# A change to a kernel

A Trainium2 kernel in raw Bass. Each change is traced through the code before it is run; then its result is given, and at the end why.

## The inputs

From the reference program:

~~~python
D_MODEL = 1024
BATCH = 1
SEQ = 256
DEPTH = 2
CONV_CH = D_MODEL // 2
CONV_WIDTH = 31
SB_HEADS = 8
SB_HEAD_DIM = 64
SB_WIDTH = SB_HEADS * SB_HEAD_DIM
Q_BLOCK = 128
EV_IN = 2 * CONV_CH + 3 * SB_WIDTH
EV_OUT_IN = CONV_CH + SB_WIDTH
LRU_WIDTH = D_MODEL
LRU_BLOCKS = 8
LRU_BLOCK_SIZE = LRU_WIDTH // LRU_BLOCKS
LRU_CONV_WIDTH = 4
LRU_C = 8.0
N_GROUPS = 4
EXPERTS_PER_GROUP = 4
N_EXPERTS = N_GROUPS * EXPERTS_PER_GROUP
TOP_K = 2
GROUP_SCORE_K = 2
D_FF_EXPERT = 512
MOE_BLOCK = 128
N_EVEN = (DEPTH + 1) // 2
N_ODD = DEPTH // 2
EPS = 1e-6
HEAD_DIM = 64
D_ATTN = 512
N_ATTN_HEADS = D_ATTN // HEAD_DIM
D_SGU = 512
N_SGU_GROUPS = 4
SGU_GROUP_DIM = D_SGU // N_SGU_GROUPS
CHUNK = 128
D_MIX = D_ATTN + D_SGU
D_IN = 3 * D_ATTN + 2 * D_SGU
D_FF = 2816
DILATED_PATTERNS = ((128, 1), (512, 4), (2048, 16))
ROPE_THETA = 500000.0
ROPE_DIM = HEAD_DIM // 4
NEG_INF = -1e30
_first_inputs = second_inputs
_narrow_inputs = second_inputs
_drawn_inputs = setup_inputs
def setup_inputs(seed=0):
    out = dict(first_inputs(seed))
    for name, value in second_inputs(seed + 1).items():
        if name != "x":
            out[name + "_2"] = value
    return out
def setup_inputs(seed=0):
    import zlib
    import numpy as np
    out = dict(_drawn_inputs(seed))
    spreads = {}
    factors = {'od_rg_b': 8.0, 'od_ig_b': 3.741}
    for name, (base, spread) in spreads.items():
        noise = np.random.default_rng([zlib.crc32(name.encode()), seed]).standard_normal(out[name].shape)
        drawn = base * np.exp(spread * noise) if base else spread * noise
        out[name] = __import__('jax').numpy.asarray(drawn.astype(out[name].dtype))
    for name, factor in factors.items():
        out[name] = (out[name] * factor).astype(out[name].dtype)
    return out
~~~

## The kernel

This version passes the check below. Parts that the changes do not touch are left out, as marked.

~~~python
from contextlib import ExitStack
import numpy as np
import concourse.bass as bass
from concourse import mybir
F32 = mybir.dt.float32
F32R = mybir.dt.float32r
ALU = mybir.AluOpType
ACT = mybir.ActivationFunctionType
X = mybir.AxisListType.X
T = 256
D = 1024
KC = D // 128
NE = 16
# ... lines 14 to 24 left out
SHAPES = {
    "x": (1, T, D), "c": (1, D), "mod_w": (2, D, 6 * D), "mod_b": (2, 6 * D),
# ... lines 27 to 39 left out
def constants():
    p = np.arange(128)[:, None]
    f = np.arange(128)[None, :]
    out = {
        "ident": p == f,
# ... lines 45 to 49 left out
        "below": p < f,
        "iota": np.broadcast_to(f, (128, 128)),
        "negdiag": np.where(p < f, 0.0, NEG),
# ... lines 53 to 63 left out
    out["sin"] = np.sin(ang.astype(np.float32))
    i = np.arange(4)[:, None]
    j = np.arange(4)[None, :]
    out["first"] = np.broadcast_to((j < i).astype(np.float32).reshape(1, 16), (128, 16))
# ... lines 68 to 74 stand in the diff
        kg = min(GRAN // n, rows // 128)
        for r in range(0, rows // 128, kg):
            plan.append(((name, idx, r * 128, c0), split, kg, n))
    def by_rows(name, idx, r0, k):
        kg = min(2, k)
        for r in range(0, k, kg):
            plan.append(((name, idx, r0 + r * 128, 0), True, kg, D))
# ... lines 82 to 87 stand in the diff
    def parts(name, order):
        for r in order:
            for half in range(2):
                plan.append(((name, (0,), r, half * 512), True, 4, 512))
    def square(name, idx, c0=0, n=2):
        for half in range(n):
            by_cols(name, idx, D, c0 + half * 512, 512)
    def feed(groups):
        for i, g in enumerate(groups):
            (w1, w3, c0, n), _ = g
            by_cols(*w1, D, c0, n)
            by_cols(*w3, D, c0, n)
# ... lines 100 to 102 left out
    def moe(l):
        for p in range(NP):
            a, b = PAIRS[p]
            by_cols("ex_w1", (l, a), D, 0, 512)
# ... lines 107 to 109 left out
            by_cols("ex_w3", (l, a), D, 0, 512)
            by_cols("ex_w1", (l, b), D, 0, 512)
            by_cols("ex_w3", (l, b), D, 0, 512)
# ... lines 113 to 117 left out
    def odd():
        stage = [(l, v, half) for l, v in MODS[3] for half in range(2)]
        def mod_piece(q, r):
            l, v, half = stage[q - 16]
            plan.append((("mod_w", (l,), 512 * r, v * D + half * 512), False, 4, 512))
        def mod_two(q):
            mod_piece(q, 0)
            mod_piece(q, 1)
        def x(c0, r):
            plan.append((("od_in_w", (0,), 512 * r, c0), True, 4, 512))
        def out(r, half):
            plan.append((("od_out_w", (0,), r, half * 512), True, 4, 512))
        for q in FIRST_MODS:
            mod_two(q)
# ... lines 132 to 137 left out
        mod_two(19)
# ... lines 139 to 141 left out
        mod_two(20)
        x(512, 1)
        mod_two(21)
        out(0, 0)
        out(0, 1)
        out(512, 0)
        out(512, 1)
        for q in LAST_MODS:
# ... lines 150 to 160 stand in the diff
    for l in range(2):
        ffn(l, "ffn1")
        for half in (0, 1, 4, 2, 3):
            by_cols("w_in_2", (l,), D, half * 512, 512)
# ... lines 165 to 169 left out
SHARED = {
    "start_pe": {"cond_T": 1, "rows_T": 4},
    "start_dve": {"identr": 1, "cond": 2, "cols": 4},
    "pads": {"even_pad": 1, "odd_pad": 1},
# ... lines 174 to 180 stand in the diff
         for i, name in enumerate(counts)}
class Weights:
    def __init__(self):
        self.plan = weight_plan()
        self.where = {p[0]: i for i, p in enumerate(self.plan)}
        self.split = [i for i, p in enumerate(self.plan) if p[1]]
        self.nth = {i: m for m, i in enumerate(self.split)}
        self.landed, n = [], [0] * NSLOT
        for i, p in enumerate(self.plan):
            n[i % NSLOT] += 32 if p[0][0] == "gates" else 16
            self.landed.append(n[i % NSLOT])
        self.ahead = self.look_ahead()
# ... lines 193 to 202 left out
MOD_ORDER = sum(MODS, ())
MOD_HALVES = [(l, v, half) for l, v in MOD_ORDER for half in range(2)]
GATES = [q for q, (l, v, half) in enumerate(MOD_HALVES) if v in (2, 5)]
def mod_bank(q):
    if q < 4:
# ... lines 208 to 214 stand in the diff
    return 4 + q % 2 if MOD_HALVES[q][1] == 5 else mod_bank(q)
def norm_bank(j, n):
    return n if j < 2 else 4 + n
class Own:
    def __init__(self, e, sem):
        self.e, self.sem, self.n = e, sem, 0
    def did(self, ins):
        ins.then_inc(self.sem, 1)
        self.n += 1
        return self.n
    def see(self, n=None):
        if n is None:
            n = self.n
        if n > 0:
            self.e.wait_ge(self.sem, n)
def bc(ap, n, axis=1):
    a = ap.unsqueeze(axis)
    shape = list(a.shape)
    shape[axis] = n
    return a.to_broadcast(shape)
# ... lines 235 to 238 left out
def mm(e, o, l, r, start, stop):
    return e.matmul(o, l, r, start=start, stop=stop, skip_group_check=True)
def mm3(e, o, L, R, start, stop):
    mm(e, o, L[0], R[0], start, False)
    mm(e, o, L[0], R[1], False, False)
    return mm(e, o, L[1], R[0], False, stop)
def program(nc, A, out):
    ctx = ExitStack()
    with ctx:
        base = [(nc.sbuf_base + 63) // 64 * 64]
        def sb(name, *shape, dt=F32, at=None):
            where = base[0] if at is None else at
            t = nc.alloc_sbuf_tensor_at(name, [128, *shape], dt, offset=where)
            if at is None:
                base[0] += (4 * int(np.prod(shape)) + 63) // 64 * 64
            return t
        sems = {}
        def S(name):
            name = PLACE.get(name, (name,))[0]
            if name not in sems:
                sems[name] = ctx.enter_context(nc.semaphore("s_" + name))
            return sems[name]
        def V(name, n):
            return S(name), PLACE.get(name, (name, 0))[1] + n
        W = Weights()
        plan = W.plan
        consts = {n: a.shape[1] for n, a in constants().items()}
        cst = sb("cst", sum(consts.values()))
        C, at = {}, 0
        for n, w in consts.items():
            C[n] = cst[:, at:at + w]
            at += w
        ident, ones, eps = C["ident"], C["ones"], C["eps"]
# ... lines 272 to 275 left out
        uT = [sb(f"uT{i}", 2, 4, T, dt=F32R, at=at + 8192 * n) for n, i in enumerate("hl")]
# ... lines 277 to 308 left out
        banks = [ctx.enter_context(nc.psum_tensor(f"bank{i}", [128, 512], F32)) for i in range(8)]
# ... lines 310 to 350 left out
        qT, kT = region(5248, 4, T), region(6272, 4, T)
        L = region(7296, 6, 512)
# ... lines 353 to 385 left out
        def diag(ap, j):
            if j == 2:
                return ap.rearrange("p (m q) -> p m q", q=128)
            return ap.rearrange("p (m n q) -> p m n q", m=2, q=128)[:, :, 0, :]
        def off(ap):
            return ap.rearrange("p (m n q) -> p m n q", m=2, q=128)[:, :, 1, :]
# ... lines 392 to 434 left out
        def sync_program(e):
# ... lines 436 to 440 left out
            for i, (key, is_split, k, n) in enumerate(plan):
                if i == W.where["ev_in_w", (0,), 0, 0] + 5:
                    for dst, src in ((qkg[:, 0, :], A["ev_q_g"][0, :]), (qkg[:, 1, :], A["ev_k_g"][0, :]), (rb[:, :], A["router_b"])):
                        e.dma_start(dst, src.partition_broadcast(128)).then_inc(S("bc"), 16)
                    e.dma_start(rw[:, :, :], A["router_w"].rearrange("(k p) n -> p k n", p=128)).then_inc(S("bc"), 16)
                    e.dma_start(cst[:, 273:], A["constants"][:, 273:]).then_inc(S("bc"), 16)
# ... lines 447 to 500 left out
        def act_split(e, ahead, i, less=0):
# ... lines 502 to 504 left out
        def act_only(e, ahead, i):
            for j in ahead.through(i):
                if j in W.nth:
                    act_round(e, j)
# ... lines 509 to 514 left out
        def dve_split(e, ahead, i, less=0):
# ... lines 516 to 522 left out
        def mod_copy(e, q, copy):
            e.wait_ge(S("used"), mod_used(q))
            if q >= 2:
                e.wait_ge(S("mod_sum"), q - 1)
            copy(mrow[:, q % 2, :], banks[mod_bank(q)][:, :]).then_inc(S("mod_row"), 1)
        def mod_vector(e, own, q):
            l, v, half = MOD_HALVES[q]
            b = banks[sum_bank(q)]
            e.wait_ge(S("mod_sum"), q + 1)
            if q in GATES:
                o = gbc[:, v // 5, half * 512:(half + 1) * 512]
                e.wait_ge(S(f"gate{v // 5}"), 16 * (l + 1))
                e.tensor_tensor(o, b[:, :], o, ALU.add).then_inc(S("mod"), 1)
                return
            h4 = slice(4 * half, 4 * half + 4)
            o = modc[:, l, {0: 0, 1: 1, 3: 2, 4: 3}[v], h4]
            ins = e.tensor_tensor(o, b[:, 0:4], c_modb[:, l, v, h4], ALU.add)
            if v in (1, 4):
                own.did(ins)
                own.see()
                own.did(e.tensor_scalar(o, o, 1.0, None, ALU.add))
                own.see()
                ins = e.tensor_tensor(o, o, (c_mix if v == 1 else c_ffn)[:, l, h4], ALU.mult)
            ins.then_inc(S("mod"), 1)
        def pool_program(e):
            def x_rms(k):
# ... lines 549 to 555 left out
                e.tensor_tensor(small[:, 6:8], small[:, 4:6], C["minushalf"][:, 0:2], ALU.pow).then_inc(S("x_rstd"), 1)
# ... lines 557 to 572 left out
            def power(at, sem):
                e.tensor_tensor(small[:, at + 2:at + 4], small[:, at:at + 2], C["minushalf"][:, 0:2], ALU.pow).then_inc(sem, 1)
# ... lines 575 to 578 left out
            e.wait_ge(S("bc"), 80)
# ... lines 580 to 599 left out
        def act_program(e):
# ... lines 601 to 612 left out
            def copy(o, i):
# ... lines 614 to 622 left out
            def norm_h(j, split):
                scale, shift = norm_scale[j]
                e.wait_ge(S("mod"), norm_mods[j])
# ... lines 626 to 641 left out
            def start():
# ... lines 643 to 646 left out
                for k, names in enumerate(row_parts):
                    at = 0
                    for name in names:
                        src = flat(name)
                        e.dma_start(rows[at:at + src.shape[0], k, :], src).then_inc(S("rows"), 16)
                        at += src.shape[0]
                mod_copy(e, 0, copy)
                norm_x(0)
                for q in range(1, UPTO["norm"]):
                    mod_copy(e, q, copy)
                act_only(e, ahead, W.where["ev_in_w", (0,), 0, 0])
                norm_h(0, True)
                act_split(e, ahead, W.where["ev_in_w", (0,), 0, 0] - 1)
            def even():
# ... lines 661 to 667 left out
                def root(g):
                    e.wait_ge(*V(f"even_ss{g}", 1))
                    e.activation(small[:, 32 + 16 * g:48 + 16 * g], small[:, 32 + 16 * g:48 + 16 * g], ACT.Sqrt, scale=1.0 / 64,
                                 bias=eps).then_inc(S(f"even_sd{g}"), 1)
                def turned(g, dst, b):
                    for pr in range(2):
                        e.wait_ge(*V("even_qkT", 2 * g + pr + 1))
# ... lines 675 to 684 left out
                turned(0, qT, 4)
                root(1)
                projected(2048, vs, 0, S("even_v"))
                turned(1, kT, 2)
                own.did(e.activation(lnc[:, 0:8], c2["lam"], ACT.Abs))
                own.see()
                for par in range(2):
                    p3 = slice(3 * par, 3 * par + 3)
                    for i in range(3 * par, 3 * par + 3):
                        e.wait_ge(*V("even_z", i + 1))
                        ins = e.activation(L[:, i, :], banks[i][:, :], ACT.Abs)
                    own.did(ins)
                    own.see()
                    own.did(e.activation(L[:, p3, :], L[:, p3, :], ACT.Exp, scale=-1.0))
                e.activation(lnc[:, 0:8], lnc[:, 0:8], ACT.Exp, scale=-1.0).then_inc(S("odd_lam"), 1)
                own.see()
# ... lines 701 to 731 stand in the diff
                mod_copy(e, 15, copy)
                norm_h(1, False)
            def moe(l):
                e.wait_ge(S("score"), l + 1)
# ... lines 736 to 740 left out
                act_only(e, ahead, W.where["ex_w1", (l, 0), 0, 0])
                e.wait_ge(S("gates"), l + 1)
                e.activation(gr[:, :, :, 0], v2(sm(384, 32), 16), ACT.Copy).then_inc(S("gr_hi"), 1)
                act_only(e, ahead, W.where["ex_w1", (l, 0), 512, 0])
                def gathered(q, half, bs):
                    for i, b in enumerate(bs):
# ... lines 747 to 753 left out
                def down(p):
                    at = W.where["ex_w2", (l, PAIRS[p][1]), 256, 0]
                    for nh, b in enumerate((2, 3)):
# ... lines 757 to 826 left out
            def odd():
# ... lines 828 to 1028 left out
        def dve_program(e):
# ... lines 1030 to 1033 left out
            def split_only(i):
                for j in ahead.through(i):
                    if j in W.nth:
                        dve_half(e, j, 0)
                        dve_half(e, j, 1)
            def tt(o, a, b, op):
                return e.tensor_tensor(o, a, b, op)
# ... lines 1041 to 1044 left out
            def stt(o, a, s, b, op0, op1):
                return e.scalar_tensor_tensor(out=o, in0=a, scalar=s, in1=b, op0=op0, op1=op1)
# ... lines 1047 to 1061 left out
            def norm_h(j, split, between=None, behind=None):
                scale, shift = norm_scale[j]
                e.wait_ge(S("mod"), norm_mods[j])
# ... lines 1065 to 1088 left out
            def ffn_x(f, n):
# ... lines 1090 to 1095 left out
                stt(o, banks[4 + j][:, :], 0.5, o, ALU.mult, ALU.add).then_inc(S("ffn_x"), 1)
            def out_x(l, part, nh, th):
# ... lines 1098 to 1101 left out
                stt(o, banks[2 * nh + th][:, :], small[:, a:a + 1], o, ALU.mult, ALU.add).then_inc(S("mix_x"), 1)
# ... lines 1103 to 1105 left out
            def residual(stage, name, r, gate, mods, parts=(0, 1)):
                for nh in parts:
# ... lines 1108 to 1110 left out
                    e.wait_ge(S("mod"), mods)
# ... lines 1112 to 1116 left out
            def start():
                e.wait_ge(S("c"), 32)
                e.tensor_copy(identr[:, :], ident).then_inc(S("identr"), 1)
                e.memset(cond32[:, :, :], 0.0).then_inc(S("cond"), 1)
                e.wait_ge(*V("cond_T", 1))
                e.wait_ge(*V("cond", 1))
                e.tensor_copy(cond32[:, :, 0], banks[0][:, 0:8]).then_inc(S("cond"), 1)
                norm_x(0)
                e.wait_ge(*V("rows_T", 4))
                for k in range(4):
                    e.tensor_copy(cols[:, k, 0:row_n[k]], banks[0][:, 128 * k:128 * k + row_n[k]]).then_inc(S("cols"), 1)
                e.wait_ge(*V("cols", 4))
                for q in range(UPTO["norm"]):
                    mod_vector(e, own, q)
                norm_h(0, True, lambda: split_only(W.where["ev_in_w", (0,), 0, 0]))
                split_to(W.where["ev_in_w", (0,), 0, 0] - 1)
            def even():
                cur, taps = [0], [0] * 4
                def conv(n):
                    for k in range(cur[0], min(cur[0] + n, 31)):
                        for c in range(4):
                            if k == 0:
                                ins = ts(eu[:, c, :], upad[:, c, 0:T], c_dw[:, 0, c:c + 1], c_dwb[:, c:c + 1], ALU.mult, ALU.add)
                            else:
                                own.see(taps[c])
                                ins = stt(eu[:, c, :], upad[:, c, k:k + T], c_dw[:, k, c:c + 1], eu[:, c, :], ALU.mult, ALU.add)
                            if k == 30 and c == 3:
                                ins.then_inc(S("even_conv"), 1)
                            else:
                                taps[c] = own.did(ins)
                    cur[0] = min(cur[0] + n, 31)
# ... lines 1148 to 1150 left out
                for i in range(2):
                    e.wait_ge(*V("even_sig", i + 1))
                    tt(upad[:, 2 * i:2 * i + 2, 30:286], eu[:, 2 * i:2 * i + 2, :], two(banks[4 + i][:, :]), ALU.mult
                       ).then_inc(S("even_u"), 1)
                e.wait_ge(*V("even_u", 2))
                e.wait_ge(*V("even_pad", 1))
# ... lines 1157 to 1159 left out
                def head_squares(g):
                    e.wait_ge(*V(("even_q", "even_k")[g], 2))
                    own.did(tt(sv, heads[g], heads[g], ALU.mult))
                    own.see()
                    e.tensor_reduce(ss[g], sv, X, ALU.add).then_inc(S(f"even_ss{g}"), 1)
                def head_norm(g):
                    e.wait_ge(*V(f"even_sd{g}", 1))
                    own.did(e.reciprocal(ss[g], ss[g]))
                    own.see()
                    own.did(tt(heads[g], heads[g], bc(ss[g], 64, 2), ALU.mult))
                    own.see()
                    tt(heads[g], heads[g], bc(qkg[:, g, :], 16), ALU.mult).then_inc(S(f"even_qn{g}"), 1)
                split_to(ev(1024) - 1)
                conv(2)
                split_to(ev(1024))
                conv(2)
                split_to(ev(1536) - 1)
                conv(1)
                split_to(ev(1536))
                e.wait_ge(S("bc"), 80)
                own.did(ts(qkg[:, 0, :], qkg[:, 0, :], 0.125, None, ALU.mult))
                head_squares(0)
                split_to(ev(2048) - 1)
                head_norm(0)
                head_squares(1)
# ... lines 1185 to 1224 stand in the diff
                mod_vector(e, own, 10)
                mod_vector(e, own, 11)
                split_only(out(0, 0))
                e.wait_ge(*V("even_usd", 1))
                own.did(e.reciprocal(sq[:, 0:T], sq[:, 0:T]))
                own.see()
                tt(eu, eu, bc(sq[:, 0:T], 4), ALU.mult).then_inc(S("even_un"), 1)
                split_only(out(0, 1))
                for i in range(2):
                    h2 = slice(2 * i, 2 * i + 2)
                    e.wait_ge(*V("even_uh", i + 1))
                    tt(catT[1][:, h2, :], eu[:, h2, :], catT[0][:, h2, :].bitcast(F32), ALU.subtract).then_inc(S("even_ul"), 1)
                residual("even", "ev_out_w", 0, gbc[:, 0, :], 6, (0,))
                mod_vector(e, own, 12)
                mod_vector(e, own, 13)
# ... lines 1240 to 1242 left out
            def moe(l):
                score, biased = sm(0, 32), sm(32, 32)
                def chain(ins):
                    own.did(ins)
                    own.see()
                e.wait_ge(S("gate_score"), l + 1)
                e.wait_ge(S("bc"), 80)
                chain(tt(v2(biased, 16), v2(score, 16), bc(rb[:, :], 2), ALU.add))
# ... lines 1251 to 1254 left out
                def above(vals, g, gt, ge):
                    v = vals.rearrange("p (g n) -> p g n", g=g)
                    vi, vj = bc(v, 4, 3), bc(v, 4, 2)
# ... lines 1258 to 1262 left out
                    own.see(n)
                    n = own.did(tt(g16(ge), g16(ge), bc(C["first"], g), ALU.mult))
                    yield
                    own.see(n)
                    n = own.did(tt(gt, ge, gt, ALU.max))
                    yield
                    own.see(n)
# ... lines 1270 to 1275 left out
                own.see(sums)
                best = own.did(e.tensor_reduce(gs, ps, X, ALU.max))
                next(by_expert)
                own.see(best)
# ... lines 1280 to 1286 left out
                own.see()
                chain(ts(gm, rank_g[:, 0:8], 1.0, None, ALU.is_lt))
                stt(v8(mask), v8(rank[:, 0:32]), 2.0, bc(gm, 4, 2), ALU.is_lt, ALU.mult).then_inc(S("mask"), 1)
# ... lines 1290 to 1294 left out
                tt(v2(em, 16), v2(em, 16), bc(d_, 16, 2), ALU.mult).then_inc(S("gates"), 1)
# ... lines 1296 to 1298 left out
                stt(pp4, member(place, 4, 0), -1.0, member(place, 4, 1), ALU.add, ALU.add).then_inc(S("place"), 1)
# ... lines 1300 to 1384 left out
                e.wait_ge(S("mod"), 16 + 8 * l)
# ... lines 1386 to 1441 left out
            def odd():
# ... lines 1443 to 1447 left out
                def conv(h):
                    cur = {}
                    for k in range(4):
                        for ch in range(4 * h, 4 * h + 4):
                            sc = c2["cw"][:, k * 8 + ch:k * 8 + ch + 1]
                            if k == 0:
                                e.wait_ge(S("odd_xb"), ch // 2 + 1)
                                ins = ts(xc[:, ch, :], xb[:, ch, 0:T], sc, c2["cb"][:, ch:ch + 1], ALU.mult, ALU.add)
                            else:
                                own.see(cur[ch])
                                ins = stt(xc[:, ch, :], xb[:, ch, k:k + T], sc, xc[:, ch, :], ALU.mult, ALU.add)
                            if k == 3 and ch % 4 == 3:
                                ins.then_inc(S("odd_xc"), 1)
                            else:
                                cur[ch] = own.did(ins)
# ... lines 1463 to 1471 left out
                def rest_of_one(h):
# ... lines 1473 to 1475 left out
                    stt(tn[:, h4, :], xb8[:, h4, :], 1.0, tn[:, h4, :], ALU.add, ALU.mult).then_inc(S("odd_m2"), 1)
# ... lines 1477 to 1490 left out
                e.wait_ge(*V("odd_pad", 1))
# ... lines 1492 to 1572 left out
            def mixer(l):
# ... lines 1574 to 1578 left out
                for n, src in ((0, m_q), (1, m_k)):
                    hv = src.rearrange("p t (h d) -> p t h d", d=64)
                    x1, x2 = hv[:, :, :, 0:8], hv[:, :, :, 8:16]
                    R = [region(7168 + i * 128, 2, 8, 8) for i in range(4)]
# ... lines 1583 to 1589 left out
                    tt(x2, R[2], R[3], ALU.add).then_inc(S("mix_rot"), 1)
                    split_to(win(4) - 1 + n)
                    e.wait_ge(S("mix_rot"), 2 * l + n + 1)
                def rest():
# ... lines 1594 to 1615 left out
                    tt(m_g, m_g, bc(lnb, 2), ALU.add).then_inc(S("sgu_g"), 1)
# ... lines 1617 to 1690 left out
            split_only(first_x[1])
            odd()
# ... lines 1693 to 1697 left out
            def last_ms(th):
                e.wait_ge(S("x_sq"), 11 + th)
                own.did(e.tensor_reduce(small[:, 4 + th:5 + th], small[:, 2 * th:2 * th + 2], X, ALU.add))
                own.see()
# ... lines 1702 to 1704 left out
            for th in range(2):
# ... lines 1706 to 1709 left out
                for nh in range(2):
                    h5 = slice(512 * nh, 512 * nh + 512)
                    stt(xn[:, th, h5], xres[:, th, h5], small[:, 6 + th:7 + th], region(0, D)[:, h5], ALU.mult, ALU.mult
                        ).then_inc(S("fin"), 1)
        def pe_program(e):
# ... lines 1715 to 1731 left out
            def tr(o, i):
                return e.transpose(o, i, ident)
            def tok_major(src, name, idx, c0, bs, chunk_ready=None, first=None):
                for r, i, k, views in pieces(name, idx, D, c0, 512):
                    for th, b in enumerate(bs):
# ... lines 1737 to 1742 left out
            def chan_major(name, idx, c0, n, bs, chunk_ready=None, bank0=None, first=None):
                for r, i, k, views in pieces(name, idx, D, c0, n, whole=False):
# ... lines 1745 to 1752 left out
                                ins = mm3(e, o, [x[:, c, f * 128:(f + 1) * 128] for x in views], [x[:, r + c, :] for x in hT],
                                          r + c == 0 and f % 2 == 0, r + c == KC - 1)
                            if bank0 is not None and f == 1 and n > 256 and r + k == KC and h == 1:
                                ins.then_inc(bank0, 1)
# ... lines 1757 to 1763 stand in the diff
                    e.wait_ge(S("mod_row"), q + 1)
                    if q == 18:
                        e.wait_ge(S("mod"), 17)
                    if q in GATES:
                        ins = mm(e, b[:, :], ones, row, True, True)
                    else:
                        for f in range(4):
                            ins = mm(e, b[:, f:f + 1], row[:, f * 128:(f + 1) * 128], ones[:, 0:1], f == 0, True)
                    ins.then_inc(S("mod_sum"), 1)
                summed[0] = max(summed[0], n)
# ... lines 1774 to 1780 stand in the diff
                        e.wait_ge(S("mod"), q - 1)
                i, k, views = take("mod_w", (l,), 512 * n, v * D + half * 512)
# ... lines 1783 to 1793 stand in the diff
                    e.wait_ge(S("norm_xa"), 2 * j + n // 2 + 1)
                    for i, c in enumerate(cs):
                        for th in range(2):
# ... lines 1797 to 1815 left out
            def start():
                e.wait_ge(S("silu"), 1)
                e.transpose(banks[0][:, 0:8], crow8, ident[0:8, 0:8]).then_inc(S("cond_T"), 1)
                for q in range(4):
                    mod_half(q, 0)
                    mod_half(q, 1)
                    if q == 1:
# ... lines 1823 to 1829 stand in the diff
                                ).then_inc(S("rows_T"), 1)
                mod_sums(UPTO["norm"])
                e.wait_ge(*V("cols", 4))
                norm(0)
            def even():
# ... lines 1835 to 1838 left out
                e.wait_ge(*V("even_q", 2))
                def turn_heads(g, src, b):
                    e.wait_ge(*V(f"even_qn{g}", 1))
# ... lines 1842 to 1856 left out
                turn_heads(1, ks, 2)
                e.wait_ge(*V("even_qk1", 2))
                for par in range(2):
# ... lines 1860 to 1876 stand in the diff
                        ins = mm(e, banks[i][:, :], C["ntri"], L[:, i, :], False, True)
                        if j < 2:
# ... lines 1879 to 1885 stand in the diff
                    for par in range(2):
                        h = 2 * ch + par
                        r = slice(64 * par, 64 * par + 64)
                        i0, i2 = 3 * par + ch // 2, 3 * par + 2
                        mm(e, b[r, c0:c0 + T], vs[:, 0, h * 64:(h + 1) * 64], L[:, i0, (ch % 2) * T:(ch % 2 + 1) * T],
                           ch % 2 == 0, False)
                        ins = mm(e, b[r, c0 + 128:c0 + T], vs[:, 1, h * 64:(h + 1) * 64], L[:, i2, ch * 128:(ch + 1) * 128],
# ... lines 1893 to 1919 stand in the diff
                for c in range(KC):
                    e.wait_ge(S("norm_ha" if c % 2 else "norm_hv"), 4 * (1 + 2 * l) + max(c // 2, 1) + 1)
                    for th in range(2):
                        ins = mm(e, banks[0][:, th * NE:(th + 1) * NE], hf[:, c, th * 128:(th + 1) * 128], rw[:, c, :],
                                 c == 0 and th == 0, c == KC - 1)
                ins.then_inc(S("score"), 1)
                e.wait_ge(S("mod_row"), UPTO[("m0", "odd")[l]])
# ... lines 1927 to 1933 left out
                m0, m1 = (mask[:, NE * th:NE * (th + 1)] for th in range(2))
                mm(e, b[:, 0:16], C["below"], m0, True, False)
                mm(e, b[:, 16:32], ones, m0, False, False)
                mm(e, b[:, 16:32], C["below"], m1, False, False)
                for m_ in (m0, m1):
                    ins = mm(e, member(b[:, 0:32], 4, 1).rearrange("p (t h) j -> p t h j", t=2), ones,
                             bc(member(m_, 2, 0), 2), False, m_ is m1)
                ins.then_inc(S("counted"), 1)
                for n, part_ in enumerate((m0, m1)):
                    for k in range(2):
                        ins = mm(e, banks[0][:, 32:40].rearrange("p (h j) -> p h j", j=4), ones, member(part_, 2, k),
                                 n + k == 0, n + k == 2)
                ins.then_inc(S("counted"), 1)
                def gather(p, half, bs):
                    if p:
                        e.wait_ge(S("hot_pool"), hot_n(l, p))
                    for n in range(2):
                        if p == 0 and n == 1:
                            e.wait_ge(S("tok_lo"), 4 * l + 4)
                        for i, b in enumerate(bs):
                            for c in range(2):
                                ch = 4 * half + 2 * i + c
                                for th in range(2):
                                    ins = mm(e, banks[b][:, c * 2 * CAP:(c + 1) * 2 * CAP],
# ... lines 1958 to 1961 left out
                def turn_hot(p):
                    g = G[p // 2 % 2][:, :, p % 2 * CAP:(p % 2 + 1) * CAP]
                    for th in range(2):
                        gates = gr[:, th, 8 * (p // 4):8 * (p // 4) + 8, :].rearrange("p (b j) c -> p b j c", b=2)[:, :, p % 4, :]
                        mm(e, two(banks[1][0:CAP, 256:260]), g[:, th, :], gates, th == 0, th == 1)
# ... lines 1967 to 1980 left out
                def turn_hidden(p, m, b):
                    e.wait_ge(S("moe_u"), 16 * l + 2 * p + m + 1)
                    for f in range(4):
                        ins = e.transpose(banks[b][:, f * CAP:(f + 1) * CAP], muf[0:CAP, f * 128:(f + 1) * 128],
                                          ident[0:CAP, 0:CAP])
# ... lines 1986 to 2003 left out
                def scatter(p):
                    e.wait_ge(S("hot_T"), NP * l + p + 1)
                    if p == 0:
                        e.wait_ge(S("mod"), 16 + 8 * l)
# ... lines 2008 to 2018 left out
                e.wait_ge(S("mod_row"), UPTO[("m0", "odd")[l]])
# ... lines 2020 to 2058 left out
                with e.If(e.value_load(flag[0:1, 0:1])):
# ... lines 2060 to 2063 left out
                    for ex in range(NE):
                        if ex:
                            e.wait_ge(S(f"late{l}_u"), 2 * ex)
                        for i in range(4):
                            e.wait_ge(S(f"late{l}_w{i}"), 16 * (2 * ex + 1) if i < 2 else 16 * (ex + 1))
                            for f in range(4):
                                o = banks[2 * (i // 2) + f // 2][:, (f % 2) * T:(f % 2 + 1) * T]
                                for c in range(4):
                                    ins = mm(e, o, w[i][:, c, f * 128:(f + 1) * 128], hf[:, 4 * (i % 2) + c, :],
# ... lines 2073 to 2075 left out
                        for j in range(4):
# ... lines 2077 to 2079 left out
                            for f in range(4):
                                e.wait_ge(S(f"late{l}_w{f // 2}"), 32 * (ex + 1))
                                ins = mm(e, banks[4 + j][:, :], u[:, f, th * 128:(th + 1) * 128],
# ... lines 2083 to 2085 left out
            def odd():
# ... lines 2087 to 2102 left out
                def gates(h):
# ... lines 2104 to 2110 left out
                    for ch in range(4 * h, 4 * h + 4):
# ... lines 2112 to 2114 left out
                                      [x[:, ch, :] for x in catT], n == 0, True)
                        if ch % 4 < 3:
                            ins.then_inc(S("odd_gate"), 1)
                        else:
# ... lines 2119 to 2127 stand in the diff
                def last_y():
                    gates(1)
                    mod_sums(20)
                project(D, (4, 5), (lambda: mod_sums(17), nothing), lambda c: (S("norm_lo"), 2 + c // 4 + 1))
                project(D + 512, (6, 7), (lambda: mod_sums(18), last_x))
                e.wait_ge(S("odd_xb"), 4)
                project(0, (6, 7), (lambda: mod_two(19), last_y))
                e.wait_ge(S("odd_gy"), 2)
                project(512, (6, 7), (lambda: mod_two(20), lambda: mod_two(21)))
                mod_sums(21)
# ... lines 2138 to 2140 left out
                mod_sums(22)
# ... lines 2142 to 2146 left out
                for q in LAST_MODS:
                    mod_two(q)
                norm(3)
            def ffn(f):
                l, pre = FFN[f]
                t = FFN_TURN[f]
                def down(g):
                    nf = 4 if g < 5 else 2
                    e.wait_ge(S("ffn_row"), f + 1)
                    for r in range(0, nf, 2):
                        i, k, views = take(pre + "_w_down_2", (l,), g * 512 + r * 128, 0)
                        e.wait_ge(S("ffn_ul"), u_n(f, g, r // 2))
                        for n, j in enumerate(LAST_DOWN[f] if g == 5 else range(4)):
# ... lines 2160 to 2169 left out
                def spread():
                    e.wait_ge(S("ffn_dg"), f + 1)
                    for half in range(2):
                        for th in range(2):
                            ins = mm(e, banks[4][:, half * T + th * 128:half * T + (th + 1) * 128], ones, dg[:, th, :],
# ... lines 2175 to 2357 left out
    for n, shape in SHAPES.items():
# ... lines 2359 to 2373 left out
~~~

## The check

Each version is built for the chip and then run in the instruction-level simulator with its race detector on. The run must end, and the outputs must be finite and agree with the reference within bounds. A version can fail by a data race, a semaphore race, a deadlock, NaN or inf, wrong values, a read of memory that it has not written, or a refusal by the build. The simulator fills memory that was never written with NaN and refuses most reads of bytes that still belong to an earlier tile.

## Change 1, to the kernel above

~~~diff
--- before.py
+++ after.py
@@ -68,7 +68,7 @@
     return {n: np.ascontiguousarray(a, dtype=np.float32) for n, a in out.items()}
 MODS = (((0, 1), (0, 0)), ((0, 2), (0, 3), (0, 4), (1, 0)), ((1, 1), (0, 5)), ((1, 2), (1, 3), (1, 4), (1, 5)))
 FIRST_MODS, LAST_MODS = (16, 17, 18), (22, 23)
-UPTO = {"start": 2, "norm": 4, "z": 8, "R": 10, "o": 12, "x1": 14, "m0": 16, "odd": 24}
+UPTO = {"norm": 4, "m0": 16, "odd": 24}
 def weight_plan():
     plan = []
     def by_cols(name, idx, rows, c0, n, split=True):
@@ -82,6 +82,9 @@
     def mod(l, v):
         for half in range(2):
             by_cols("mod_w", (l,), D, v * D + half * 512, 512, False)
+    def mod_of(q):
+        l, v, half = MOD_HALVES[q]
+        by_cols("mod_w", (l,), D, v * D + half * 512, 512, False)
     def mods(stage):
         for l, v in MODS[stage]:
             mod(l, v)
@@ -150,11 +153,14 @@
             mod_two(q)
     mods(0)
     square("ev_in_w", (0,), 0, 5)
-    mods(1)
+    for q in (4, 5, 6, 7, 8, 9):
+        mod_of(q)
     parts("ev_out_w", (512,))
-    mod(*MODS[2][0])
+    for q in (10, 11, 12, 13):
+        mod_of(q)
     parts("ev_out_w", (0,))
-    mod(*MODS[2][1])
+    for q in (14, 15):
+        mod_of(q)
     moe(0)
     odd()
     moe(1)
@@ -174,7 +180,7 @@
     "even_pe": {"even_qkT": 4, "even_z": 6, "even_R": 6, "even_o": 2, "even_mean": 1, "even_var": 1},
     "even_act": {"even_sig": 2, "even_q": 2, "even_k": 2, "even_sd0": 1, "even_qk0": 2, "even_sd1": 1, "even_v": 2,
                  "even_qk1": 2, "even_ln": 2, "even_w": 6, "even_oh": 2, "even_usq": 1, "even_usd": 1, "even_uh": 2},
-    "even_dve": {"even_u": 2, "even_ss0": 1, "even_qn0": 1, "even_ss1": 1, "even_qn1": 1, "even_L": 6, "even_d": 6,
+    "even_dve": {"even_u": 2, "even_ss0": 1, "even_qn0": 1, "even_ss1": 1, "even_qn1": 1, "even_L": 6,
                  "even_ol": 2, "even_conv": 1, "even_uc": 1, "even_un": 1, "even_ul": 2},
 }
 PLACE = {name: (shared, sum(list(counts.values())[:i])) for shared, counts in SHARED.items()
@@ -208,7 +214,7 @@
         return 4 + q
     if q == 18:
         return 1
-    return (6 if q < 10 else 2 if q < 14 else 4 if q < 16 else 2) + q % 2
+    return (6 if q < 8 else 2 if q < 14 else 4 if q < 16 else 2) + q % 2
 def sum_bank(q):
     if q == 18:
         return 2
@@ -701,31 +707,35 @@
                 for par in range(2):
                     p3 = slice(3 * par, 3 * par + 3)
                     e.activation(L[:, p3, :], L[:, p3, :], ACT.Ln, bias=1.0).then_inc(S("even_ln"), 1)
+                    mod_copy(e, 4 + par, copy)
                 for n, i in enumerate((2, 0, 1, 5, 3, 4)):
-                    d = diag(L[:, i, :], i % 3)
-                    e.wait_ge(*V("even_d", n + 1))
-                    if i % 3 < 2:
-                        e.activation(off(L[:, i, :]), off(banks[i][:, :]), ACT.Exp)
-                    e.activation(d, d, ACT.Exp).then_inc(S("even_w"), 1)
+                    e.wait_ge(*V("even_R", n + 1))
+                    e.activation(L[:, i, :], banks[i][:, :], ACT.Exp).then_inc(S("even_w"), 1)
+                act_only(e, ahead, out(512, 0))
+                mod_copy(e, 6, copy)
                 for i in range(2):
                     e.wait_ge(*V("even_o", i + 1))
                     e.activation(catT[0][:, 4 + 2 * i:6 + 2 * i, :], two(banks[i][:, :]), ACT.Copy
                                  ).then_inc(S("even_oh"), 1)
-                act_only(e, ahead, out(512, 0))
+                mod_copy(e, 7, copy)
                 act_only(e, ahead, out(512, 1))
+                mod_copy(e, 8, copy)
+                mod_copy(e, 9, copy)
                 act_only(e, ahead, out(0, 0))
+                mod_copy(e, 10, copy)
+                mod_copy(e, 11, copy)
                 act_only(e, ahead, out(0, 1))
                 e.wait_ge(*V("even_uc", 1))
                 e.activation(usq, eu, ACT.Square).then_inc(S("even_usq"), 1)
                 e.wait_ge(*V("even_var", 1))
                 e.activation(sq[:, 0:T], banks[1][:, 0:T], ACT.Sqrt, scale=1.0 / 512, bias=eps).then_inc(S("even_usd"), 1)
+                mod_copy(e, 12, copy)
                 e.wait_ge(*V("even_un", 1))
                 seen = [own.did(e.activation(eu[:, c, :], eu[:, c, :], ACT.Silu, scale=c2["ln_g"][:, c:c + 1],
                                              bias=c2["ln_b"][:, c:c + 1])) for c in range(4)]
                 for i in range(2):
                     own.see(seen[2 * i + 1])
                     e.activation(catT[0][:, 2 * i:2 * i + 2, :], eu[:, 2 * i:2 * i + 2, :], ACT.Copy).then_inc(S("even_uh"), 1)
-                mod_copy(e, 12, copy)
                 mod_copy(e, 13, copy)
                 norm_x(1)
                 mod_copy(e, 14, copy)
@@ -1185,40 +1195,26 @@
                 split_to(ev(2048))
                 head_norm(1)
                 conv(9)
-                for q in range(4, UPTO["z"]):
-                    mod_copy(e, q, e.tensor_copy)
-                    conv(1)
-                    if q > 4:
-                        mod_vector(e, own, q - 1)
                 for par in range(2):
                     e.wait_ge(*V("even_ln", par + 1))
                     for i in range(3 * par, 3 * par + 3):
-                        seen = own.did(stt(L[:, i, :], banks[i][:, :], 0.0, L[:, i, :], ALU.max, ALU.add))
-                        own.see(seen)
-                        d = diag(L[:, i, :], i % 3)
-                        tt(d, d, bc(C["below"], d.shape[1]), ALU.mult).then_inc(S("even_L"), 1)
-                mod_vector(e, own, 7)
+                        stt(L[:, i, :], banks[i][:, :], 0.0, L[:, i, :], ALU.max, ALU.add).then_inc(S("even_L"), 1)
+                mod_vector(e, own, 4)
+                mod_vector(e, own, 5)
+                conv(3)
+                split_only(out(512, 0))
                 conv(2)
-                for n, i in enumerate((2, 0, 1, 5, 3, 4)):
-                    d = diag(L[:, i, :], i % 3)
-                    e.wait_ge(*V("even_R", 3 * (n // 3) + 3))
-                    tt(d, diag(banks[i][:, :], i % 3), bc(C["negdiag"], d.shape[1]), ALU.add).then_inc(S("even_d"), 1)
-                mod_copy(e, 8, e.tensor_copy)
-                conv(1)
-                mod_copy(e, 9, e.tensor_copy)
-                conv(1)
                 for i in range(2):
                     c2_ = slice(4 + 2 * i, 6 + 2 * i)
                     e.wait_ge(*V("even_oh", i + 1))
                     tt(catT[1][:, c2_, :], two(banks[i][:, :]), catT[0][:, c2_, :].bitcast(F32), ALU.subtract
                        ).then_inc(S("even_ol"), 1)
+                split_only(out(512, 1))
+                mod_vector(e, own, 6)
+                mod_vector(e, own, 7)
+                conv(4)
                 mod_vector(e, own, 8)
                 mod_vector(e, own, 9)
-                conv(2)
-                mod_copy(e, 10, e.tensor_copy)
-                split_only(out(512, 0))
-                mod_copy(e, 11, e.tensor_copy)
-                split_only(out(512, 1))
                 conv(31)
                 e.wait_ge(*V("even_mean", 1))
                 stt(eu, bc(banks[0][:, 0:T], 4), -1.0 / 512, eu, ALU.mult, ALU.add).then_inc(S("even_uc"), 1)
@@ -1757,7 +1753,7 @@
                     ins.then_inc(S("used"), 1)
                     if first is not None and r == 0:
                         first()
-            made, summed = [0], [0]
+            summed = [0]
             def mod_sums(n):
                 for q in range(summed[0], n):
                     b, row = banks[sum_bank(q)], mrow[:, q % 2, :]
@@ -1774,7 +1770,7 @@
             def mod_half(q, n):
                 l, v, half = MOD_HALVES[q]
                 b = banks[mod_bank(q)]
-                if n == 0 and q not in FIRST_MODS:
+                if n == 0 and q not in FIRST_MODS and q not in (8, 9):
                     e.wait_ge(*V("cond", 2))
                     if q >= UPTO["norm"]:
                         mod_sums(q - 1)
@@ -1783,11 +1779,9 @@
                 for c in range(k):
                     ins = mm(e, b[32 * c:32 * c + 32, :], cond32[:, 4 * n + c, :], views[0][:, c, :], n == 0, n > 0)
                 ins.then_inc(S("used"), 1)
-            def mods_to(point):
-                for q in range(made[0], UPTO[point]):
-                    mod_half(q, 0)
-                    mod_half(q, 1)
-                made[0] = UPTO[point]
+            def mod_two(q):
+                mod_half(q, 0)
+                mod_half(q, 1)
             def norm(j):
                 for n, cs in enumerate(NORM_PAIRS):
                     e.wait_ge(S("norm_xv"), 2 * j + n // 2 + 1)
@@ -1823,7 +1817,6 @@
                         e.wait_ge(S("cst"), 16)
                     if q:
                         mod_sums(q)
-                made[0] = UPTO["norm"]
                 e.wait_ge(S("rows"), row_dmas)
                 for k in range(4):
                     e.transpose(banks[0][:, 128 * k:128 * k + row_n[k]], rows[0:row_n[k], k, :], ident[0:row_n[k], 0:row_n[k]]
@@ -1860,17 +1853,22 @@
                     r = slice(64 * par, 64 * par + 64)
                     for j in range(2):
                         for m in range(2):
-                            ins = mm(e, banks[3 * par + j][:, m * T:(m + 1) * T], kT[r, 2 * j + m, 0:128],
-                                     qT[r, 2 * j + m, :], m == 0, m == 1)
-                        ins.then_inc(S("even_z"), 1)
+                            mm(e, banks[3 * par + j][:, m * T:(m + 1) * T], kT[r, 2 * j + m, 0:128],
+                               qT[r, 2 * j + m, :], m == 0, False)
+                        mm(e, diag(banks[3 * par + j][:, :], j), ident, bc(C["negdiag"], 2), False, True
+                           ).then_inc(S("even_z"), 1)
                     for m in range(4):
-                        ins = mm(e, banks[3 * par + 2][:, m * 128:(m + 1) * 128], kT[r, m, 128:256], qT[r, m, 128:256],
-                                 m == 0, m == 3)
-                    ins.then_inc(S("even_z"), 1)
+                        mm(e, banks[3 * par + 2][:, m * 128:(m + 1) * 128], kT[r, m, 128:256], qT[r, m, 128:256],
+                           m == 0, False)
+                    mm(e, diag(banks[3 * par + 2][:, :], 2), ident, bc(C["negdiag"], 4), False, True
+                       ).then_inc(S("even_z"), 1)
                 e.wait_ge(*V("even_sig", 2))
-                mods_to("z")
-                mod_sums(UPTO["z"])
+                mod_two(4)
+                mod_two(5)
+                mod_sums(5)
                 for par in range(2):
+                    if par:
+                        mod_sums(6)
                     for j in (2, 0, 1):
                         i = 3 * par + j
                         e.wait_ge(*V("even_L", max(i, 3 * par + 2) + 1))
@@ -1879,7 +1877,8 @@
                             ins = mm(e, off(banks[i][:, :]), C["nones"],
                                      L[:, 3 * par + 2, j * 256:(j + 1) * 256].rearrange("p (m q) -> p m q", q=128), False, True)
                         ins.then_inc(S("even_R"), 1)
-                mods_to("R")
+                mod_two(6)
+                mod_two(7)
                 for ch in range(4):
                     b, c0 = banks[ch // 2], (ch % 2) * T
                     e.wait_ge(*V("even_w", 5 + ch // 2))
@@ -1893,27 +1892,32 @@
                                  False, True)
                     if ch % 2:
                         ins.then_inc(S("even_o"), 1)
-                mod_sums(UPTO["R"])
-                mods_to("o")
+                mod_two(8)
+                mod_two(9)
+                mod_sums(8)
                 e.wait_ge(*V("even_ol", 2))
                 part("ev_out_w", 512, 0, True, False)
-                e.wait_ge(S("mod"), UPTO["R"])
+                mod_sums(9)
+                e.wait_ge(S("mod"), 8)
                 part("ev_out_w", 512, 1, True, False)
-                mod_sums(UPTO["o"])
+                mod_two(10)
+                mod_two(11)
                 e.wait_ge(*V("even_conv", 1))
                 for c in range(4):
                     ins = mm(e, banks[0][:, 0:T], ones, eu[:, c, :], c == 0, c == 3)
                 ins.then_inc(S("even_mean"), 1)
+                mod_two(12)
                 e.wait_ge(*V("even_usq", 1))
                 for c in range(4):
                     ins = mm(e, banks[1][:, 0:T], ones, usq[:, c, :], c == 0, c == 3)
                 ins.then_inc(S("even_var"), 1)
-                mods_to("x1")
+                mod_two(13)
                 part("ev_out_w", 0, 0, False, True, lambda c: V("even_ul", c // 2 + 1))
-                mod_sums(UPTO["x1"])
+                mod_sums(14)
                 part("ev_out_w", 0, 1, False, True)
                 e.wait_ge(S("even_x"), 2)
-                mods_to("m0")
+                mod_two(14)
+                mod_two(15)
                 norm(1)
             def moe(l):
                 e.wait_ge(S("bc"), 80)
@@ -2119,9 +2123,6 @@
                             ins.then_inc(S("used"), 1)
                 def nothing():
                     pass
-                def mod_two(q):
-                    mod_half(q, 0)
-                    mod_half(q, 1)
                 def last_x():
                     gates(0)
                     mod_sums(19)
~~~

### Trace

1. Hunks in order.
 - `UPTO` loses its inner points. `mod_of` is added, and the plan is split into q 4-9, 10-13 and 14-15.
 - `even_d` (6) leaves the "even_dve" semaphore.
 - `mod_bank`: q 8 and 9 move from banks 6 and 7 to banks 2 and 3.
 - ACT `even`: mod copies 4 to 11 arrive. The six Exps now read `banks[i]` directly and wait on `even_R` at n + 1.
 - DVE `even`: the mod copies, the `below` multiply and the `even_d` block go. `mod_vector` calls and `conv` counts move.
 - PE: `negdiag` is added into `even_z` by an identity matmul, `mods_to` becomes `mod_two`, `mod_half` skips its waits for q 8 and 9, and the sums move.
 - `odd` drops its local `mod_two`.

2. Plan order. `MOD_HALVES` runs (0,1),(0,0),(0,2),(0,3),(0,4),(1,0),(1,1),(0,5), so q 4-5 is v=2, 6-7 is v=3, 8-9 is v=4, 10-11 is (1,0), 12-13 is (1,1) and 14-15 is (0,5). The old `mods(1)` gave q 4 to 11 before `ev_out_w` 512. Now 10 and 11 come after it, and the PE takes 8, 9, part 512, 10, 11, 12, 13, part 0, 14, 15. The plan and the takes agree. `mod_two` is now defined at program level in the PE, before `odd` calls it, so the name still resolves.

3. Semaphore places. "even_dve" counts are summed in order: u 2, ss0 1, qn0 1, ss1 1, qn1 1, L 6, then ol. Removing `even_d` lowers `even_ol` and later thresholds by six, and the six increments went with it. ACT's wait on `even_d` also went. `even_L` still gets one increment for each of six i. This closes by count.

4. The new z matmuls. For j=0, the matmul m=0 starts bank 3*par, m=1 continues, then `mm(e, diag(...), ident, bc(C["negdiag"], 2), False, True)` adds NEG where p >= f. The output view is [128, 2, 128] and the moving operand is [128, 2, 128]; for j=2 both are [128, 4, 128]. Stationary and moving operands are in SBUF and the output lies in one bank. The bits of those columns were set by the preceding matmuls, so the add accumulates, as the Trainium skill's PSUM page states for a matmul without `first_mm`. Does the PE read `negdiag` before its load? If it lies in the later constants DMA counted in `bc`, DVE's `e.wait_ge(S("bc"), 80)` precedes `even_qn0`, and the PE waits for `even_qn0` before turning heads. The read is ordered.

5. Dropping the `below` multiply. At a masked place, z is about NEG, exp(-|z|) is 0, Ln(1+0) is 0, and max(z, 0) is 0, so L becomes 0 without the multiply. The final Exp over the whole bank gives 0 there too. The values agree in intent.

6. Mod traffic, q 4 to 7. PE makes q4 in bank 6 and q5 in bank 7. ACT copies q4 after the first Ln, and `mod_sums(5)` waits for `mod_row` 5. ACT then does the second Ln and copy 5, with `mod_sum` at 4 already reached. PE par 0 needs `even_L` 3, which needs only `even_ln` 1. `mod_sums(6)` needs `mod_row` 6, which follows without R. DVE's `mod_vector(4)` needs `mod_sum` 5. `mod_half(6)` waits for `mod` 5, which that vector supplies. No cycle shows up to here.

7. q 8 and 9 in banks 2 and 3 with the waits skipped. Are the Exps of banks 2 and 3 finished? The o loop waits for `even_w` 5 and then 6; order (2,0,1,5,3,4) puts bank 3 fifth and bank 2 first, so both reads have completed. DVE's reads of those banks precede `even_L`. The skip closes for the banks themselves. `mod_copy(8)` on ACT needs `mod_sum` 7, which `mod_sums(8)` supplies after the two products.

8. The Exp loop on ACT. The old chain was DVE waiting `even_R` at `3 * (n // 3) + 3`, then `even_d`, then ACT's Exp. So no L of a parity was overwritten before all three R of that parity were complete. The new lines are `e.wait_ge(*V("even_R", n + 1))` and `e.activation(L[:, i, :], banks[i][:, :], ACT.Exp)`. Does anything still read L[:, i] after that increment?
 - PE, par 0, runs j = 2, 0, 1. The trip j=2 does `C["ntri"], L[:, 2, :]` into bank 2 and increments `even_R` to 1.
 - The trip j=0 does ntri on L[:, 0, :], then `mm(e, off(banks[i][:, :]), C["nones"], L[:, 3 * par + 2, j * 256:(j + 1) * 256]...)`, which reads L[:, 2, 0:256], and increments to 2.
 - The trip j=1 reads L[:, 2, 256:512] and increments to 3.
 - ACT at n=0 has i=2. It waits for `even_R` 1 only, then writes all of L[:, 2, :]. The PE reads of L[:, 2] for j=0 and j=1 come after that increment.

9. Could something else order ACT behind those reads? ACT's earlier operations are the two Ln passes and `mod_copy` 4 and 5. Copy 5 waits for `used` of q5 and `mod_sum` 4, both before the R loop. The PE trips j=0 and j=1 wait only on `even_L` 3, not on ACT. The lines between the ntri matmul and the increment are all printed, and none waits. The engines synchronise only through semaphores, as the Trainium skill's overview says, so the pair is unordered.

10. Middle and last trips. n=1 (i=0) and n=2 (i=1) overwrite L[:, 0] and L[:, 1], read only in their own trips, so they are safe. n=3 has i=5: it waits for `even_R` 4, then overwrites L[:, 5, :], which par 1, j=0 and j=1, still read through `3 * par + 2` = 5. The same fault recurs. n=4 and n=5 are safe.

11. Remaining places, briefly. The o loop reads exponentiated L after `even_w` 5 and 6, which covers all six. `mod_copy(6)` follows `act_only(out(512, 0))` on ACT and precedes the o evacuation. PE needs no `even_oh` before making q6 to q9, but `mod_sums(8)` needs `mod_row` 8, which ACT reaches after `even_o` 2, already posted. No deadlock shows there.

12. Weighing. The unordered write of L[:, 2, :] against the PE reads is present on every schedule, since no semaphore path joins them, and a race detector sees it even when timing happens to be kind. If ACT wins, R would also be wrong, but the race is met first. The forecast is a data race between ACT's Exp into L[:, 2, :] and the `nones` matmuls on L[:, 2, :].

Verdict before the run: it fails with a data race (chance of passing: 4 in 100).

### Result

The version failed with a data race.

~~~text
RaceCondition: Single-core race (core 0)
WRITE(arena_70) without proper synchronization with prior op READ(arena_70) which is PE instruction #463, but this WRITE is only synchronized with PE instructions through #461.
Prior Instruction I-9144 :  PE Matmult out=[dt.float32@bank0_set+128:[[512, 128], [256, 2], [1, 128]]] in=[dt.float32@arena_70_set+8320:[[12320, 128], [1, 256]], dt.float32@cst_49_set+401:[[1473, 128], [1, 128]]] start_tensor_calc=False stop_tensor_calc=True tile_size=(128, 128) tile_position=(0, 0)  update:S[s_even_pe]++1
Current Instruction I-1214 : ACT Activation wait:S[s_even_pe]>=11 out=[dt.float32@arena_70_set+8320:[[12320, 128], [1, 512]]] in=[dt.float32@bank2_set:[[512, 128], [1, 512]], 0, 1, 0] func=ActivationFunctionType.Exp  update:S[s_even_act]++1
~~~

## Trying a fix

Step 8 found this. `s_even_pe>=11` is four `even_qkT`, six `even_z` and one `even_R`: ACT's Exp into `L[:, 2, :]` passes PE #461, while #463 is trip j=0's `nones` read. Step 10's i=5 case is cured by the same restored count.

~~~diff
--- before.py
+++ after.py
@@ -710,5 +710,5 @@
                     mod_copy(e, 4 + par, copy)
                 for n, i in enumerate((2, 0, 1, 5, 3, 4)):
-                    e.wait_ge(*V("even_R", n + 1))
+                    e.wait_ge(*V("even_R", 3 * (n // 3) + 3))
                     e.activation(L[:, i, :], banks[i][:, :], ACT.Exp).then_inc(S("even_w"), 1)
                 act_only(e, ahead, out(512, 0))
~~~

The wait becomes 3 for par 0 and 6 for par 1, so every read of `L[:, 2, :]` or `L[:, 5, :]` precedes its overwrite. No cycle appears: par 0 needs no Exp, and par 1's `mod_sums(6)` needs only copies 4 and 5, which ACT issues before the loop. The remaining risk is a second fault in the moved mod products and sums, whose slot waits stand partly in left-out lines; the printed counts close. Chance of passing: 87 in 100.

The patched version passed the check.

The run confirms that waits of 3 and 6 clear the race and bring no deadlock (not run on a chip). The patch cures the fault. In this loop order i=2 and i=5 come first and need exactly those counts, so only the Exps' overlap with their own parity's R trips goes. The forecast's "every read of `L[:, 2, :]` or `L[:, 5, :]` precedes its overwrite" holds for the R loop only; the o loop reads them afterwards.

## Why change 1 failed

The rule that decides the case comes from the code and the overview page of the Trainium skill: engines order only through semaphores, so an in-place overwrite by another engine needs a wait, direct or through a third engine, that covers the last read of the values it replaces.

Before the change, DVE waited `3 * (n // 3) + 3` and raised `even_d`, on which ACT waited, so all three trips had completed. A chip could be harmed, since the Exp may overwrite data that the PE has yet to read (not run).

The trace in hindsight. Step 8 decided it, and steps 9 and 10 hold with it. Step 10's second place, i=5 at `even_R` 4, is not shown by the failing run; the patched version waits for 6 there. Step 4's ordering of `negdiag` rests on "If it lies in the later constants DMA", since the constants' widths are partly left out. The patched version leaves the identity matmuls, the bank 2 and 3 reuse and the dropped `below` multiply as they were, so those doubts are settled for the simulator only.

To carry over. When a later stage that overwrites a buffer in place moves from a wait on a whole group to a wait per item, list every read of each item: one shared by later trips, as L[:, 2] is here, must wait for the last of them.
